# A change to a kernel

A Trainium2 kernel in raw Bass. Each change is traced through the code before it is run; then its result is given, and at the end why.

## The inputs

From the reference program:

~~~python
D_MODEL = 1024
BATCH = 1
SEQ = 512
DEPTH = 1
CONV_DIM = D_MODEL
CONV_KERNEL = 31
SSM_EXPAND = 2
SSM_DIM = SSM_EXPAND * D_MODEL
SSM_HEAD_DIM = 64
SSM_HEADS = SSM_DIM // SSM_HEAD_DIM
SSM_GROUPS = 4
SSM_STATE = 128
SSM_CONV = 4
SSM_CHUNK = 128
SSM_BC = 2 * SSM_GROUPS * SSM_STATE
FFN_DIM = 2816
FFN_CONV = 3
DN_ALPHA = (2 * DEPTH) ** 0.25
DN_BETA = (8 * DEPTH) ** -0.25
LN_EPS = 1e-5
RMS_EPS = 1e-5
IN_SIZES = (2 * CONV_DIM, SSM_DIM, SSM_DIM + SSM_BC, SSM_HEADS, D_MODEL, D_MODEL)
IN_DIM = sum(IN_SIZES)
DEPTH_2 = 2
N_META = 16
MIX_WIDTH = D_MODEL
ATTN_WIDTH = MIX_WIDTH // 2
CONV_WIDTH = MIX_WIDTH - ATTN_WIDTH
HEAD_DIM = 64
N_Q_HEADS = ATTN_WIDTH // HEAD_DIM
N_KV_HEADS = 2
GROUP = N_Q_HEADS // N_KV_HEADS
KV_WIDTH = N_KV_HEADS * HEAD_DIM
CONV_GROUPS = 8
CONV_K = 3
WINDOW = 128
BLOCK = 128
LEAD_PAD = BLOCK - N_META
ROPE_THETA = 500000.0
ROT_DIM = HEAD_DIM // 4
D_FF = 4 * D_MODEL
IN_WIDTH = ATTN_WIDTH + 2 * KV_WIDTH + 3 * CONV_WIDTH
def setup_inputs(seed=0):
    out = dict(first_inputs(seed))
    for name, value in second_inputs(seed + 1).items():
        if name != "x":
            out[name + "_2"] = value
    return out
def setup_inputs(seed=0):
    import zlib
    import numpy as np
    out = dict(_drawn_inputs(seed))
    spreads = {}
    factors = {'conv_dw_b': 4.177,
     'conv_ln_g': 3.74,
     'conv_ln_b': 7.72,
     'ssm_conv_b': 6.191,
     'ssm_d': 6.994,
     'ssm_norm_w': 3.715,
     'ffn_dw_b': 6.411,
     'sinks_2': 8.0}
    for name, (base, spread) in spreads.items():
        noise = np.random.default_rng([zlib.crc32(name.encode()), seed]).standard_normal(out[name].shape)
        drawn = base * np.exp(spread * noise) if base else spread * noise
        out[name] = __import__('jax').numpy.asarray(drawn.astype(out[name].dtype))
    for name, factor in factors.items():
        out[name] = (out[name] * factor).astype(out[name].dtype)
    return out
~~~

## The kernel

This version passes the check below. Parts that the changes do not touch are left out, as marked.

~~~python
import math
from contextlib import ExitStack
import numpy as np
import concourse.bass as bass
from concourse import mybir
F32 = mybir.dt.float32
F32R = mybir.dt.float32r
ALU = mybir.AluOpType
ACT = mybir.ActivationFunctionType
AX_X = mybir.AxisListType.X
P = 128
D = 1024
KD = D // P
# ... lines 14 to 16 left out
GROUPS, STATE, CHUNK = 4, 128, 128
CHUNKS = T // CHUNK
GH = HEADS // GROUPS
GP = GH // 2
XBC = SSM + 2 * GROUPS * STATE
XT, BT0, CT0, XBCT = SSM // P, SSM // P, SSM // P + GROUPS, XBC // P
# ... lines 23 to 29 stand in the diff
FFN = 2816
FT = FFN // P
ALPHA = 2.0 ** 0.25
LAYERS = 2
# ... lines 34 to 36 left out
L = T + META
# ... lines 38 to 48 left out
UNIT = 16 * P
class Stage:
    def __init__(self, name, u0, first_tiles, n, nm, nk):
        self.name, self.u0, self.z0, self.n, self.nm, self.nk = name, u0, first_tiles, n, nm, nk
    def slot(self, s):
        return (self.u0 + s) % 2
    def used(self, i, s):
        return (self.u0 + s) // 2 + i
def make_plan(device=False):
    plan, u, z = {}, 0, 0
    ahead = [("dt", 1, 1, KD), ("glu0", 1, 2, KD), ("xbc", XBCT // 2, 2, KD), ("z_glu", 4 * GROUPS - 1, 2, KD)]
    first = ahead if device else [("dt", 1, 1, KD), ("xbc", XBCT // 2, 2, KD), ("z_glu", 4 * GROUPS, 2, KD)]
    first += [("gate_b", KD // 2, 2, KD), ("ssm_out", KD, 1, XT), ("gate_a", KD // 2, 2, KD),
# ... lines 62 to 65 left out
    for name, n, nm, nk in first + [(f"{a}_{l}", n, nm, nk) for l in range(LAYERS) for a, n, nm, nk in layer]:
        plan[name] = Stage(name, u, z, n, nm, nk)
# ... lines 68 to 70 left out
PLAN, UNITS = make_plan()
WORK, _ = make_plan(True)
def _source():
    glu, z = [PLAN["z_glu"].u0 + 2 * j + j % 2 for j in range(KD)], [PLAN["z_glu"].u0 + 2 * j + 1 - j % 2 for j in range(KD)]
    order = [0, glu[0], *range(1, PLAN["z_glu"].u0)]
    for g in range(GROUPS):
        order += [glu[2 * g + 1], z[2 * g], z[2 * g + 1], *glu[2 * g + 2:2 * g + 3]]
    order += range(len(order), UNITS)
# ... lines 79 to 84 stand in the diff
    for name, n in [("ln_in_g", KD), ("ln_in_b", KD), ("conv_w", KD * TAPS), ("conv_b", KD), ("conv_ln_g", KD),
                    ("conv_ln_b", KD), ("ssm_w", XBCT * 4), ("ssm_b", XBCT), ("ssm_d", XT), ("ssm_norm", XT),
                    ("ln1_g", KD), ("ln1_b", KD), ("ffn_w", 2 * FT * 3), ("ffn_b", 2 * FT), ("ln2_g", KD),
# ... lines 88 to 95 left out
CONST1 = {"ident": 0, "ones": 128, "causal": 256, "last": 384}
# ... lines 97 to 99 left out
def build(nc, xT, metaT, wstream, cols_d, heads_d, const1_d, const2_d, acs_d, outT):
    ctx = ExitStack()
    with ctx:
        sems = {}
        def sem(name):
            sems[name] = ctx.enter_context(nc.semaphore(name))
            return sems[name]
        top = [1280]
        def fixed(name, n, dt=F32):
            at = top[0]
            top[0] += 4 * n + (-4 * n) % 256
            return nc.alloc_sbuf_tensor_at(name, [P, n], dt, offset=at)
# ... lines 112 to 117 stand in the diff
        ahi = fixed("ahi", KD * L, F32R)
        alo = fixed("alo", KD * L, F32R)
        mu, std, rstd = (nc.alloc_sbuf_tensor_at(name, [P, L], F32, offset=top[0] + 4 * L * j)
                         for j, name in enumerate(("mu", "std", "rstd")))
        R = top[0] + 12 * L + (-12 * L) % 256
        R_END = 228200 // 32 * 32
        def at(name, off, n, dt=F32, parts=P):
            assert R + off + 4 * n <= R_END, (name, R + off + 4 * n - R_END)
            return nc.alloc_sbuf_tensor_at(name, [parts, n], dt, offset=R + off)
        TB = 4 * T
# ... lines 128 to 143 left out
        dt_raw = at("dt_raw", ssd0, T, parts=32)
        acs_rows = at("acs_rows", ssd0 + TB, T, parts=32)
        a_diag = at("a_diag", ssd0 + 2 * TB, HEADS, parts=32)
        dtt = [at(f"dtt{s}", ssd0 + 3 * TB + 4 * P * s, P) for s in range(7)]
        heads = at("heads", ssd0 + 31 * TB, 8, parts=32)
# ... lines 149 to 169 left out
        gb = at("gb", ssd0 + 8 * TB, KD * T)
# ... lines 171 to 180 left out
        assert (2 * FT + 4 + KD) * TB <= H0
# ... lines 182 to 210 left out
        ya = at("ya", s0 + 5 * LB, 4 * L)
        rstd_sq = mu
        spare = [((e - 8 * UNIT) // 256 * 256, (e - 4 * UNIT) // 256 * 256) for e in ((KD + FFH) * LB, (KD + 2 * FFH) * LB)]
# ... lines 214 to 219 stand in the diff
            return PS[0:parts, b * 512 + off:b * 512 + off + n]
        def wide(b):
            return PS[:, b * 512:(b + 2) * 512].rearrange("p (a c) -> p a c", a=2)[:, :, 0:HALF]
        class Span:
            def __init__(self, meta):
                self.first, self.n, self.parts = (0, L, 2) if meta else (META, T, 1)
                self.width = self.n // self.parts
            def of(self, t, k):
                return t[:, k * L + self.first:(k + 1) * L]
            def half(self, t, k, h, stride=L):
                c = k * stride + self.first * (stride == L) + h * self.n // 2
# ... lines 231 to 233 left out
            def fit(self, ap):
                return split2(ap) if self.parts == 2 else ap
            def psum(self, b):
# ... lines 237 to 242 stand in the diff
                return stage.slot(u % 2) * 4
            if stage.nm == 1:
                return 4 + 2 * (u % 2)
            return 4 * ((u + stage.n // 2 - 1) % 2) if stage.nk == KD and stage.name[0] == "o" else 4 * (u % 2)
# ... lines 247 to 268 left out
        causal, last_row = const1[:, 256:384], const1[:, 384:512]
        const_in, params_in, meta_in, const2_in = sem("const_in"), sem("params_in"), sem("meta_in"), sem("const2_in")
        glu_lo = sem("glu0_half_lo")
# ... lines 272 to 277 stand in the diff
        turn = {"pool": sem("turn_pool")}
        class Counter:
            def __init__(self, s, base=0):
                self.sem, self.base = s, base
        def norm_sems(name, what="pe act dve hi lo"):
            return {a: sem(f"{name}_{a}") for a in what.split()}
        def after(eng, counter, value):
            eng.wait_ge(counter.sem, value + counter.base)
# ... lines 286 to 339 left out
        def hold(eng, s, value, who):
            if isinstance(s, Counter):
                s, value = s.sem, value + s.base
            if isinstance(value, int):
                assert value >= 0
                if value > 0:
                    eng.wait_ge(s, value)
            else:
                eng.wait_ge(s, value)
                eng.sem_inc(turn[who])
        def units(stage, body, first=0, end=None):
            for u in range(first, stage.n if end is None else end):
                body(u // 2, u % 2)
        @block.sync
        def _(sp):
            for j in range(X_PARTS):
                c = slice(j * KD // X_PARTS * T, (j + 1) * KD // X_PARTS * T)
# ... lines 357 to 366 stand in the diff
                                 ).then_inc(raw_in[s], 16)
            for u in range(UNITS // 2 * 2, UNITS):
                sp.wait_ge(lo_ready, u - 1)
                sp.dma_start(raw[u % 2][:, :], wstream[u]).then_inc(raw_in[u % 2], 16)
            last = span_of(LAYERS - 1)
            for h in range(2):
                for k in range(KD):
                    if pool_adds(h, k):
                        sp.wait_ge(yg_ok, XT + h * KD + k + 1)
                    else:
                        after(sp, layers[-1]["n_mpost"]["dve"], h * KD + k + 1)
                    sp.dma_start(outT[:, k, h * T // 2:(h + 1) * T // 2], last.half(hres, k, h)).then_inc(out_done, 16)
            sp.wait_ge(out_done, 32 * KD)
        @block.gpsimd
        def _(pool):
            def low(u):
                pool.wait_ge(hi_ready, u + 1)
                pool.wait_ge(lo_ready, u)
                nc.gpsimd.tensor_tensor(wlo[u % 2][:, :], raw[u % 2][:, :], whi[u % 2][:, :].bitcast(F32),
                                        ALU.subtract).then_inc(lo_ready, 1)
            half = slice(0, KD * P)
            pool.wait_ge(raw_in[1], 16)
# ... lines 389 to 392 left out
            pool.wait_ge(hi_ready, 1)
            nc.gpsimd.tensor_tensor(dt_block(wlo[0]), dt_block(raw[0]), dt_block(whi[0]).bitcast(F32), ALU.subtract
                                    ).then_inc(lo_ready, 1)
            half = slice(KD * P, UNIT)
            pool.wait_ge(hi_ready, 2)
            nc.gpsimd.tensor_tensor(wlo[1][:, half], raw[1][:, half], whi[1][:, half].bitcast(F32), ALU.subtract
                                    ).then_inc(lo_ready, 1)
            with pool.Fori(0, GROUPS) as g:
                def gated(j):
                    hold(pool, y_ok, g * GP + (j + 1), "pool")
                    hold(pool, zs_ok, 2 * g + (j // 2 + 1), "pool")
                    t = cut(xbc, g * (GP * T) + j * T, T)
# ... lines 405 to 410 stand in the diff
                    after(pool, n["sq"], k + 1)
                    nc.gpsimd.drain()
# ... lines 413 to 417 left out
            last = span_of(LAYERS - 1)
            for h in range(2):
                for k in range(KD if h == 0 else POOL_ADDS):
                    after(pool, layers[-1]["n_mpost"]["dve"], h * KD + k + 1)
                    r = last.half(hres, k, h)
                    nc.gpsimd.tensor_tensor(r, r, last.half(zres, k, h), ALU.add).then_inc(yg_ok, 1)
        @block.tensor
        def _(pe):
            def passes(out, w, blk, hi, lo, first, last):
                wh, wl = (t[:, blk * P:(blk + 1) * P] for t in w)
                n = len(out)
                for o, h in zip(out, hi):
                    nc.tensor.matmul(o, wh, h, start=first, stop=False)
                for o, h in zip(out, lo):
                    nc.tensor.matmul(o, wh, h, start=False, stop=False)
                for j in range(n):
# ... lines 434 to 448 stand in the diff
            def half_tile(stage, w, u, m, h, ks, hi, lo, span, stride, done=None):
                for k in ks:
                    mm = passes([bank(split_banks(stage, span, u) + 2 * m + h, span.n // 2)], w, m * stage.nk + k,
                                [span.half(hi, k, h, stride)], [span.half(lo, k, h, stride)], k == 0, k == stage.nk - 1)
                if done is not None:
                    mm.then_inc(done, 1)
            def linear(stage, hi, lo, width, parts=1, ready=None, together=0, hooks=None, amid=None,
                       end=None, stride=None, first=0, begun=0, behind=0):
                hooks, amid, end = hooks or {}, amid or {}, end or stage.n
                all_k = range(stage.nk)
                def unit(i, s):
                    claim(stage, i, s)
# ... lines 461 to 467 stand in the diff
                        for s in units:
                            for m in range(stage.nm):
                                tile(stage, hi, lo, width, parts, s, m, [k], None, stride, first)
                straight = max([2 if ready else 0] + [u + 1 for u in (*hooks, *amid)])
                straight = min(straight + straight % 2, end)
                for u in range(begun, straight):
                    i, s = u // 2, u % 2
                    if ready and u == 0:
# ... lines 476 to 479 left out
                        early((0,), range(together, behind or stage.nk))
                        if behind:
                            claim(stage, 0, 1)
                        for k in range(behind, stage.nk if behind else 0):
                            early((0,), [k])
                            early((1,), [k - behind])
                    elif (together or behind) and u == 1:
                        for m in range(stage.nm):
                            tile(stage, hi, lo, width, parts, 1, m, range(together or stage.nk - behind, stage.nk), None,
                                 stride, first)
# ... lines 490 to 563 left out
            def first_units(stage, w, n, span, amid):
                for h in range(2):
                    both = range(KD - 3 if h else KD if w[1] is not w2[stage.slot(1)] else 0)
                    orders = [(k, (0, 1)) for k in both] + [(k, (u,)) for u in range(2) for k in range(len(both), KD)]
                    for step, (k, us) in enumerate(orders):
                        after(pe, n["lo"], h * KD + k + 1)
                        for u in us:
                            if h == 0 and k == 0:
                                pe.wait_ge(lo_ready, stage.u0 + u + 1)
# ... lines 573 to 586 left out
            def unscaled(n, stage, span=every, end=None):
# ... lines 588 to 591 left out
                linear2(stage, ahi, alo, span, normed(n), 4, {1: sums}, {2: lambda: after(pe, n["std"], 1)}, end,
                        stride=L, first=span.first)
# ... lines 594 to 622 left out
            pe.wait_ge(lo_ready, 1)
            for k in range(KD):
                after(pe, n_in["lo"], k + 1)
                mm = dt_tile(k)
                if k == KD - 1:
                    mm.then_inc(unit_done, 1)
                tile(WORK["glu0"], ahi, alo, T, 1, 0, 0, [k])
            pe.wait_ge(lo_ready, 2)
# ... lines 631 to 654 left out
                tile(WORK["gate_b"], ahi, alo, T, 1, 0, m, range(KD), 4 + 2 * WORK["gate_b"].slot(0))
# ... lines 656 to 753 left out
            linear(WORK["ssm_out"], yn_hi, yn_lo, T, ready=lambda k: pe.wait_ge(ylo_ok, k + 1), behind=XT // 2)
# ... lines 755 to 764 left out
            for i in range(KD // 2):
                for t in range(2):
                    hold(pe, psum_free[0], (stage.u0 + 1) // 2 + 2 * i + (t - 1), "pe")
                    for s in range(2):
# ... lines 769 to 778 left out
                        mm.then_inc(unit_done, 1)
            shifted_rows(n_2, r2_ok, res2, sums_2)
            spin(11, 6)
            for l, y in enumerate(layers):
# ... lines 783 to 793 left out
                def part(u, m, ks=range(KD)):
                    if m == 0 and ks[0] == 0:
                        i, s = (u - 1) // 2, (u - 1) % 2
                        pe.wait_ge(lo_ready, stage.u0 + u + 1)
# ... lines 798 to 902 left out
                for h in range(2):
                    for u in (2, 3):
# ... lines 905 to 907 left out
                        for m in range(2):
                            half_tile(stage, w2[slot], u, m, h, range(KD), ahi, alo, span, L,
                                      (unit_done if m else tile0_done) if h else layer_sems["half_done"])
# ... lines 911 to 916 left out
                for h in range(2):
                    if h:
                        linear2(WORK[f"up{h}_{l}"], ahi, alo, span, stride=L, first=span.first)
# ... lines 920 to 923 left out
                sums_at = stage.slot(0) * 4 + 2 if span.parts == 2 else 1
                for h in range(2):
                    for u in (KD - 2, KD - 1):
# ... lines 927 to 929 left out
                        for ks in (range(FFH // 2), range(FFH // 2, FFH)):
                            half_tile(stage, w2[slot], u, 0, h, ks, f2hi, f2lo, span, span.n,
                                      (unit_done if h else layer_sems["half_done"]) if ks[0] else None)
                            if h and u == KD - 2 and ks[0] == 0:
# ... lines 934 to 937 left out
        def _(act):
# ... lines 939 to 941 left out
            def split_next(stage, i, s):
                if isinstance(i, int) and stage.u0 + 2 * i + s + 2 >= UNITS:
                    hold(act, unit_done, stage.u0 + s + 2 * i + 1, "act")
# ... lines 945 to 951 stand in the diff
                    split_next(stage, i, s)
                    body(i, s, stage.slot(s))
                units(stage, unit, first, end)
# ... lines 955 to 962 left out
            def ln_std(n, pe_odd=True):
                after(act, n["pe"], 1 + KD if pe_odd else 2)
                nc.scalar.activation(std[:, 0:P], bank(6, P), ACT.Sqrt, bias=col("eps5", 0), scale=1.0 / D
                                     ).then_inc(n["act"].sem, 1)
            def carried(n, dst, tiles=range(FIRST, KD)):
                for k in tiles:
                    c = slice(k * T, (k + 1) * T)
                    nc.scalar.activation(dst[:, c], alo[:, c].bitcast(F32), ACT.Copy, scale=ALPHA).then_inc(n["hi"].sem, 1)
# ... lines 971 to 979 left out
            def shifted_copies(n):
                after(act, n["pe"], 5)
                nc.scalar.activation(rstd[:, 0:T], bank(5), ACT.Copy).then_inc(n["act"].sem, 1)
                after(act, n["dve"], OFF)
                nc.scalar.activation(mu[:, 0:T], bank(4), ACT.Copy).then_inc(n["act"].sem, 1)
            def ln_out(n, src, g, b, func, dst, hi, tiles=range(KD), pe_odd=True, count=None):
                for k in tiles:
                    after(act, n["dve"], (summed(pe_odd) + 1 if count is None else count) + k + 1)
                    nc.scalar.activation(dst(k), src[:, k * T:(k + 1) * T], func, bias=col(b, k), scale=col(g, k))
                    if hi is not None:
                        drain()
                        nc.scalar.activation(hi[:, k * T:(k + 1) * T], dst(k), ACT.Copy).then_inc(n["hi"].sem, 1)
                    else:
# ... lines 993 to 1003 stand in the diff
                nc.scalar.activation(span.cols(sq3[q % 2], h), src, ACT.Square).then_inc(n["sq"].sem, 1)
            def root_half(n, nk, h, b, span):
                after(act, n["pe"], h + 1)
                nc.scalar.activation(span.cols(std, h), bank(b, span.n // 2), ACT.Sqrt, bias=col("eps6", 0),
                                     scale=1.0 / (nk * P)).then_inc(n["std"].sem, 1)
            def fold_half(post, n, g, k, h, span):
                after(act, post["dve"], h * KD + k + 1)
                nc.scalar.activation(span.half(ahi, k, h), span.half(hres, k, h), ACT.Copy, scale=col(g, k)
                                     ).then_inc(n["hi"].sem, 1)
# ... lines 1013 to 1017 left out
            def root(n, nk, b, span=every):
                after(act, n["pe"], 1)
                nc.scalar.activation(span.fit(std[:, 0:span.n]), span.psum(b), ACT.Sqrt, bias=col("eps6", 0),
                                     scale=1.0 / (nk * P)).then_inc(n["std"].sem, 1)
            def fold(n, g, k, span=every):
                t = span.of(hres, k)
                nc.scalar.activation(span.of(ahi, k), t, ACT.Copy, scale=col(g, k)).then_inc(n["hi"].sem, 1)
# ... lines 1025 to 1033 left out
            act.wait_ge(raw_in[0], 16)
            nc.scalar.activation(dt_block(whi[0]), dt_block(raw[0]), ACT.Copy).then_inc(hi_ready, 1)
            act.wait_ge(raw_in[1], 16)
            nc.scalar.activation(whi[1][:, KD * P:UNIT], raw[1][:, KD * P:UNIT], ACT.Copy).then_inc(hi_ready, 1)
# ... lines 1038 to 1045 left out
            def dt_exponential():
# ... lines 1047 to 1050 left out
                nc.scalar.activation(dtt[1][:, :], dtt[0][:, :], ACT.Exp, scale=-1.0).then_inc(dt_exp, 1)
                nc.scalar.activation(a_diag[:, :], const1[0:32, 0:32], ACT.Copy, scale=heads[:, 2:3]).then_inc(dt_exp, 1)
            stage = WORK["xbc"]
            def xbc_unit(i, s, slot):
                for m in range(2):
                    k = 4 * i + (2 * s + m)
                    nc.scalar.activation(cut(xbc, 2048 * i + (2 * s + m) * T, T), bank(2 * slot + m), ACT.Identity,
                                         bias=col("ssm_b", k), scale=col("ssm_w", 4 * k + 3)).then_inc(conv4_acc, 1)
# ... lines 1059 to 1069 left out
            nc.scalar.activation(acs_rows[:, :], bank(6, parts=32), ACT.Copy).then_inc(acs_out, 1)
            nc.scalar.activation(tok[:, 0:128], bank(4, P, P), ACT.Copy).then_inc(acs_out, 1)
# ... lines 1072 to 1083 left out
            def x_copy(g, j):
                nc.scalar.activation(x_slot[j % 2][:, :], cut(xbc, g * (GP * T) + j * T, T), ACT.Copy).then_inc(x_ok, 1)
            def group_start(g):
                nc.scalar.activation(b_slot[:, :], cut(xbc, g * T + BT0 * T, T), ACT.Copy).then_inc(b_ok, 1)
# ... lines 1088 to 1098 left out
            for g in range(GROUPS):
# ... lines 1100 to 1119 left out
                def head(q):
# ... lines 1121 to 1128 left out
                    for c in range(CHUNKS):
                        cs = slice(c * CHUNK, (c + 1) * CHUNK)
# ... lines 1131 to 1139 left out
                def bt_copy():
                    hold(act, bt_ps, g + 1, "act")
                    hold(act, st_ps, g, "act")
                    nc.scalar.activation(bt_sb[:, 0:384], bank(2, 384), ACT.Copy).then_inc(bt_ok, 1)
# ... lines 1144 to 1157 left out
                nc.scalar.activation(rstd[:, 0:1], ident[:, 0:1], ACT.Exp, scale=0.0)
# ... lines 1159 to 1175 left out
                    glu_unit(3)
            for s in range(2):
                act.wait_ge(acs_in[s], 16 * (HEADS // 2 + 1))
# ... lines 1179 to 1184 stand in the diff
                    o = nc.scalar.activation(dst[:, (2 * u + m) * T:(2 * u + m + 1) * T], bank(b + 2 * slot + m), ACT.Sigmoid)
                o.then_inc(psum_free[slot], 1)
            def y_high(tiles):
                for k in tiles:
                    act.wait_ge(y_normed, k + 1)
                    nc.scalar.activation(yn_hi[:, k * T:(k + 1) * T], xbc[:, k * T:(k + 1) * T], ACT.Copy
                                         ).then_inc(yhi_ok, 1)
            stage = WORK["gate_b"]
# ... lines 1193 to 1196 left out
            act.wait_ge(ss_ps, 1)
            nc.scalar.activation(rst[:, :], bank(4), ACT.Sqrt, bias=col("eps5", 0), scale=1.0 / (GP * P)
                                 ).then_inc(ss_std, 1)
# ... lines 1200 to 1214 stand in the diff
            gate(stage, 1, ga)
            ln_squares(n_conv, vout, pe_odd=False)
            gate(stage, 2, ga)
# ... lines 1218 to 1223 left out
            sigmoids(stage, 3, ga)
            def mix_unit(i, s, slot):
                for m in range(2):
                    hold(act, mix_ok, 4 * i + (2 * s + m + 1), "act")
                    c = 2048 * i + (2 * s + m) * T
                    nc.scalar.activation(cut(mixhi, c, T), cut(gb, c, T), ACT.Copy).then_inc(mixhi_ok, 1)
            evacuate(WORK["conv_out"], mix_unit)
# ... lines 1231 to 1242 left out
            def up_unit(i, s, slot):
                for m in range(2):
                    k = 2 * i + (s + m * FT)
                    hold(act, flo_ok, 2 * i, "act")
                    nc.scalar.activation(fg[s][m][:, :], bank(2 * slot + m), ACT.Identity, bias=col("ffn_b", k),
                                         scale=col("ffn_w", 3 * k + 2)).then_inc(fa_ok, 1)
# ... lines 1249 to 1251 left out
                nc.scalar.activation(cut(fhi, 2 * T * i + s * T, T), fg[s][1][:, :], ACT.Copy).then_inc(fhi_ok, 1)
# ... lines 1253 to 1257 left out
            last = stage_d.n - 1
# ... lines 1259 to 1271 left out
            for l, y in enumerate(layers):
# ... lines 1273 to 1277 left out
                for u in range(3):
# ... lines 1279 to 1282 left out
                    act.wait_ge(unit_done, stage.u0 + u + 1)
# ... lines 1284 to 1313 left out
                def token_rms(b):
# ... lines 1315 to 1318 left out
                    nc.scalar.activation(small[:, 48 + b:49 + b], small[:, 48 + b:49 + b], ACT.Sqrt, bias=col("eps6", 0),
                                         scale=1.0 / 512).then_inc(y["astd_ok"].sem, 1)
                def turned_y(b):
                    after(act, y["yt_ps"], b - n0 // 2 + 1)
                    t0_, skip = max(b * WIN - LEAD, 0), LEAD if b == 0 else 0
                    for j in range(4):
                        o = nc.scalar.activation(ya[:, j * L + t0_:j * L + t0_ + WIN - skip],
                                                 bank(far if b == NB - 1 else far + 3, WIN - skip, j * P + skip), ACT.Copy,
                                                 scale=col(f"attn_g_{l}", j))
# ... lines 1328 to 1357 left out
                for k in range(4):
                    nc.scalar.activation(span.of(ahi, k), span.of(ya, k), ACT.Copy
                                         ).then_inc(y["n_attn"]["hi"].sem, 1)
                for k in range(4):
                    after(act, y["n_conv"]["dve"], k + 1)
                    nc.scalar.activation(ahi[:, (4 + k) * L:(5 + k) * L], nv[k % 2][:, :], ACT.Copy
                                         ).then_inc(y["n_conv"]["hi"].sem, 1)
# ... lines 1365 to 1371 left out
                def out_half(u, h, m):
# ... lines 1373 to 1376 left out
                    else:
                        act.wait_ge(unit_done, stage.u0 + u + 1)
# ... lines 1379 to 1410 left out
                for h in range(2):
# ... lines 1412 to 1424 left out
                    def first_relus(s):
                        act.wait_ge(unit_done, stage.u0 + s + 1)
# ... lines 1427 to 1490 left out
        def _(dve):
            drain = nc.vector.drain
            v = nc.vector
            def low(s, n, after_pool=None):
                hold(dve, hi_ready, n + 1, "dve")
                if after_pool is not None:
                    dve.wait_ge(lo_ready, after_pool)
                v.tensor_tensor(wlo[s][:, :], raw[s][:, :], whi[s][:, :].bitcast(F32), ALU.subtract
                                ).then_inc(lo_ready, 1)
            def low_at(u, after_pool=False):
                low(u % 2, u, u if after_pool else None)
            def low_next(stage, i, s):
                low(stage.slot(s), 2 * i + (stage.u0 + s + 2))
            def tap(acc, ps, w, sh, n=T):
                return v.scalar_tensor_tensor(acc[:, sh:n], ps[:, 0:n - sh], w, acc[:, sh:n], ALU.mult, ALU.add)
            def layer_norm(n, src, hi, lo, each=None, pe_odd=True, units=(), late=None):
# ... lines 1507 to 1524 left out
                def act_low(k):
# ... lines 1526 to 1529 left out
                    v.tensor_tensor(lo[:, c], src[:, c], hi[:, c].bitcast(F32), ALU.subtract).then_inc(n["lo"].sem, 1)
# ... lines 1531 to 1565 left out
            def shifted_norm(n, src, lo, each, rows, copied):
# ... lines 1567 to 1589 left out
                def act_low(k):
                    after(dve, n["hi"], FIRST + k + 1)
                    c = slice(k * T, (k + 1) * T)
                    v.tensor_tensor(lo[:, c], src[:, c], ahi[:, c].bitcast(F32), ALU.subtract).then_inc(n["lo"].sem, 1)
# ... lines 1594 to 1610 left out
            def lows(n, k, src, first, span=every):
                after(dve, n["hi"], k + 1)
                v.tensor_tensor(span.of(alo, first + k), src, span.of(ahi, first + k).bitcast(F32), ALU.subtract
                                ).then_inc(n["lo"].sem, 1)
# ... lines 1615 to 1622 left out
            def low_spare(j, u):
                dve.wait_ge(hi_ready, u + 1)
                v.tensor_tensor(wx[j][1][:, :], raw[u % 2][:, :], wx[j][0][:, :].bitcast(F32), ALU.subtract
                                ).then_inc(lo_ready, 1)
# ... lines 1627 to 1631 left out
            def residual_half(n, g, span, h, hn, hg, beside):
# ... lines 1633 to 1635 left out
                def low_half(k):
                    if hn is not None:
                        after(dve, hn["hi"], h * KD + k + 1)
                        v.scalar_tensor_tensor(span.half(alo, k, h), span.half(hres, k, h), col(hg, k),
                                               span.half(ahi, k, h).bitcast(F32), ALU.mult, ALU.subtract
                                               ).then_inc(hn["lo"].sem, 1)
# ... lines 1642 to 1668 left out
            def fold(n, g, k, span):
                after(dve, n["hi"], k + 1)
                v.scalar_tensor_tensor(span.of(alo, k), span.of(hres, k), col(g, k), span.of(ahi, k).bitcast(F32),
                                       ALU.mult, ALU.subtract).then_inc(n["lo"].sem, 1)
# ... lines 1673 to 1700 left out
            def long_taps(tiles, a, b, start=None):
                for w in range(a, b) if start is None else [start + k for k in range(a, b)]:
                    drain()
                    for u in tiles:
                        src, acc = cut(vpad, u * VW + w, T), cut(vout, u * T, T)
                        wc = col("conv_w", u * TAPS + w)
                        if isinstance(w, int) and w == 0:
                            v.tensor_scalar(acc, src, wc, col("conv_b", u), ALU.mult, ALU.add)
                        else:
                            v.scalar_tensor_tensor(acc, src, wc, acc, ALU.mult, ALU.add)
# ... lines 1711 to 1779 left out
            late_tiles = [u for u in range(2, KD, 2)]
# ... lines 1781 to 1870 left out
            long_taps([KD - 1], TAPS_AT[1], LAST_TAPS[0])
# ... lines 1872 to 1877 left out
            low_next(stage, 2 * g, 1)
# ... lines 1879 to 1882 left out
            long_taps([KD - 1], *LAST_TAPS[0:2])
            y_out(3)
            low_next(stage, 2 * g + 1, 0)
# ... lines 1886 to 1888 left out
            stage_b = WORK["gate_b"]
            low_at(stage_b.u0 + 2)
            long_taps([KD - 1], *LAST_TAPS[1:3])
            dve.wait_ge(ss_std, 1)
            v.reciprocal(rst[:, :], rst[:, :]).then_inc(ss_rec, 1)
# ... lines 1894 to 1901 stand in the diff
            for k in range(XT):
                c = slice(k * T, (k + 1) * T)
                if k % GP == 0:
# ... lines 1905 to 1908 left out
                    y_low(k - 2)
            y_low(XT - 2)
            y_low(XT - 1)
# ... lines 1912 to 1931 stand in the diff
                add_up(vout[:, u * T:(u + 1) * T], vout_ok)
            low_at(stage_a.u0 + 2)
            low_at(stage_a.u0 + 3)
            layer_norm(n_conv, vout, chi, clo, pe_odd=False, units=(stage_a.u0 + 4,), late=(4, stage_a.u0 + 5))
            stage_c = WORK["conv_out"]
            def mix_unit(i, s):
                slot = stage_c.slot(s)
                g = stage_c.u0 + s + 1
                for m in range(2):
# ... lines 1941 to 1943 left out
                    else:
                        hold(dve, unit_done, 2 * i + g, "dve")
# ... lines 1946 to 1949 left out
                    v.tensor_tensor(cut(gb, c, T), cut(gb, c, T), cut(ga, c, T), ALU.add).then_inc(mix_ok, 1)
                low_next(stage_c, i, s)
                for m in range(2):
                    c = 2048 * i + (2 * s + m) * T
                    hold(dve, mixhi_ok, 4 * i + (2 * s + m + 1), "dve")
                    v.tensor_tensor(cut(mixlo, c, T), cut(gb, c, T), cut(mixhi, c, T).bitcast(F32), ALU.subtract
# ... lines 1956 to 1958 left out
            def w_o_tile(k):
# ... lines 1960 to 1962 left out
                else:
                    dve.wait_ge(unit_done, stage_w.u0 + u + 1)
# ... lines 1965 to 2025 left out
            def down_tile(k):
# ... lines 2027 to 2032 left out
                dve.wait_ge(unit_done, 2 * k + stage_d.u0 + 2)
# ... lines 2034 to 2055 left out
            for l, y in enumerate(layers):
# ... lines 2057 to 2066 left out
                w2 = f"conv2_w_{l}"
# ... lines 2068 to 2091 left out
                def gated(j):
                    dve.wait_ge(unit_done, stage.u0 + 4 + j)
# ... lines 2094 to 2105 left out
                def b_gate(j):
# ... lines 2107 to 2109 left out
                    else:
                        dve.wait_ge(unit_done, stage.u0 + u + 1)
# ... lines 2112 to 2267 left out
                for u in range(KD - 2):
                    slot = stage.slot(u % 2)
                    dve.wait_ge(unit_done, stage.u0 + u + 1)
# ... lines 2271 to 2277 left out
                def zadd(u, h):
                    if h:
                        dve.wait_ge(unit_done, stage.u0 + u + 1)
# ... lines 2281 to 2320 left out
def _stream(i):
# ... lines 2322 to 2328 left out
    gate_a, gate_b = (_blocks(w_in[:, o[j]:o[j + 1]]) for j in (4, 5))
# ... lines 2330 to 2332 left out
    def pairs(stage, b, order=None):
# ... lines 2334 to 2443 left out
~~~

## The check

Each version is built for the chip and then run in the instruction-level simulator with its race detector on. The run must end, and the outputs must be finite and agree with the reference within bounds. A version can fail by a data race, a semaphore race, a deadlock, NaN or inf, wrong values, a read of memory that it has not written, or a refusal by the build. The simulator fills memory that was never written with NaN and refuses most reads of bytes that still belong to an earlier tile.

## Change 1, to the kernel above

~~~diff
--- before.py
+++ after.py
@@ -23,7 +23,7 @@
 TAPS = 31
 TAPS_AT = [0, 4, 5, 8, 9, 11, 13, 16, 31]
 LAST_TAPS = [9, 13, 16]
-LOWS_AT = (3, 10)
+OUT_TAPS = (0, 8, 16, 22, 28)
 TAPS_GATE = 3
 FIRST_TAPS = 3
 POOL_ADDS = 5
@@ -79,6 +79,7 @@
     assert sorted(order) == list(range(UNITS))
     return order
 SOURCE = _source()
+CAST0, CASTS = WORK["ssm_out"].u0, 6
 COLS = {}
 def _place_cols():
     at = 0
@@ -112,6 +113,7 @@
         const1 = fixed("const1", N1)
         cols = fixed("cols", NCOLS + 8)
         scrap = iter(8 * [cols[:, NCOLS + j:NCOLS + j + 1] for j in range(8)])
+        raw_at = [top[0], top[0] + 4 * UNIT]
         raw = [fixed(f"raw{s}", UNIT) for s in range(2)]
         whi = [fixed(f"whi{s}", UNIT, F32R) for s in range(2)]
         wlo = [fixed(f"wlo{s}", UNIT, F32R) for s in range(2)]
@@ -214,6 +216,8 @@
         spare.append(((KD + 2 * FFH) * LB, s0 + 3 * LB + (-s0 - 3 * LB) % 256))
         wx = [(at(f"whx{j}", o, UNIT, F32R), at(f"wlx{j}", o1, UNIT, F32R)) for j, (o, o1) in enumerate(spare)]
         w2 = [(whi[j], wlo[j]) for j in range(2)]
+        w_raw = tuple(nc.alloc_sbuf_tensor_at(f"w_raw_{a}", [P, UNIT], F32R, offset=raw_at[j]) for j, a in enumerate(("hi", "lo")))
+        w3 = [w_raw, w2[CAST0 % 2], w2[(CAST0 + 1) % 2]]
         assert a0 + 16384 + 2048 * NB <= s0 and s0 + 9 * LB <= H0, (a0, s0, H0)
         PS = ctx.enter_context(nc.psum_tensor("PS", [P, 8 * 512], F32))
         def bank(b, n=512, off=0, parts=P):
@@ -237,6 +241,12 @@
                 return wide(b) if self.parts == 2 else bank(b)
             def tile(self, slot, m):
                 return self.psum((slot * 2 + m) * self.parts)
+        def by_cast(u):
+            return CAST0 <= u < CAST0 + CASTS
+        def weights(u):
+            return w3[(u - CAST0) % 3] if by_cast(u) else w2[u % 2]
+        def raw_loads(u):
+            return 16 * (u // 2 + 1 - (CASTS // 2 if u >= CAST0 + CASTS else 0))
         every = Span(True)
         def split_banks(stage, span, u):
             if span.parts == 2:
@@ -272,6 +282,7 @@
         x_in_s = [sem(f"x_loaded{j}") for j in range(X_PARTS)]
         raw_in = [sem(f"raw_in{s}") for s in range(2)]
         hi_ready, lo_ready = sem("whi_ready"), sem("wlo_ready")
+        cast_in = [sem(f"cast_in{j}") for j in range(3)]
         unit_done, tile0_done = sem("unit_done"), sem("tile0_done")
         psum_free = [sem(f"psum_free{s}") for s in range(2)]
         out_done = sem("out_done")
@@ -357,10 +368,12 @@
                 sp.dma_start(x_in[:, c], xT[:, c]).then_inc(x_in_s[j], 16)
             sp.dma_start(raw[1][:, :], wstream[SOURCE[1]]).then_inc(raw_in[1], 16)
             sp.dma_start(raw[0][:, 0:KD * P], wstream[SOURCE[0]][:, 0:KD * P]).then_inc(raw_in[0], 16)
-            for u in range(2, WORK["gate_b"].u0 + 1):
+            for u in (*range(2, CAST0), CAST0 + CASTS):
                 sp.wait_ge(lo_ready, u - 1)
+                if u == CAST0 + CASTS:
+                    sp.wait_ge(unit_done, CAST0 + CASTS - 2)
                 sp.dma_start(raw[u % 2][:, :], wstream[SOURCE[u]]).then_inc(raw_in[u % 2], 16)
-            with sp.Fori((WORK["gate_b"].u0 + 1) // 2, UNITS // 2) as i:
+            with sp.Fori((CAST0 + CASTS + 1) // 2, UNITS // 2) as i:
                 for s in range(2):
                     sp.wait_ge(lo_ready, 2 * i + s - 1)
                     sp.dma_start(raw[s][:, :], wstream[bass.ds(2 * i + s, 1)].rearrange("a p n -> (a p) n")
@@ -405,6 +418,23 @@
                     nc.gpsimd.tensor_tensor(t, t, zs[j][:, :], ALU.mult).then_inc(yg_ok, 1)
                 for j in range(GP):
                     gated(j)
+            def cast(j):
+                if j == 0:
+                    pool.wait_ge(lo_ready, CAST0)
+                else:
+                    pool.wait_ge(unit_done, CAST0 + j - 2)
+                nc.gpsimd.dma_start(w3[j % 3][0][:, :], wstream[CAST0 + j]).then_inc(cast_in[j % 3], 16)
+            def added(j):
+                pool.wait_ge(hi_ready, CAST0 + j + 1)
+                nc.gpsimd.dma_start(w3[j % 3][1][:, :], wstream[CAST0 + j], accum_op=ALU.add
+                                    ).then_inc(cast_in[j % 3], 16)
+            cast(0)
+            cast(1)
+            added(0)
+            added(1)
+            for j in range(2, CASTS):
+                cast(j)
+                added(j)
             def add_squares(n, span):
                 a = acc2[:, 0:span.n]
                 for k in range(1, KD):
@@ -434,15 +464,20 @@
                     mm = nc.tensor.matmul(out[j], wl, hi[j], start=False, stop=last)
                 return mm
             def claim(stage, i, s):
-                hold(pe, lo_ready, stage.u0 + s + 1 + 2 * i, "pe")
+                if by_cast(stage.u0 + 2 * i + s):
+                    j = stage.u0 + 2 * i + s - CAST0
+                    pe.wait_ge(cast_in[j % 3], 32 * (j // 3 + 1))
+                    pe.sem_inc(lo_ready, 1)
+                else:
+                    hold(pe, lo_ready, stage.u0 + s + 1 + 2 * i, "pe")
                 hold(pe, psum_free[stage.slot(s)], stage.used(i, s), "pe")
-            def tile(stage, hi, lo, width, parts, s, m, ks, base=None, stride=None, first=0):
+            def tile(stage, hi, lo, width, parts, s, m, ks, base=None, stride=None, first=0, i=0):
                 slot = stage.slot(s)
                 base = slot * 2 * parts if base is None else base
                 out = [bank(base + m * parts + h, width) for h in range(parts)]
                 for k in ks:
                     cs = [k * (stride or width * parts) + first + h * width for h in range(parts)]
-                    mm = passes(out, w2[slot], m * stage.nk + k, [hi[:, c:c + width] for c in cs],
+                    mm = passes(out, weights(stage.u0 + 2 * i + s), m * stage.nk + k, [hi[:, c:c + width] for c in cs],
                                 [lo[:, c:c + width] for c in cs], k == 0, k == stage.nk - 1)
                 if ks[-1] == stage.nk - 1:
                     mm.then_inc(tile0_done if m < stage.nm - 1 else unit_done, 1)
@@ -461,7 +496,7 @@
                     for m in range(stage.nm):
                         if m and isinstance(i, int) and 2 * i + s in amid:
                             amid[2 * i + s]()
-                        tile(stage, hi, lo, width, parts, s, m, all_k, None, stride, first)
+                        tile(stage, hi, lo, width, parts, s, m, all_k, None, stride, first, i)
                 def early(units, ks):
                     for k in ks:
                         ready(k)
@@ -945,7 +980,7 @@
                     return
                 slot = stage.slot(s)
                 hold(act, unit_done, stage.u0 + s + 1 + 2 * i, "act")
-                hold(act, raw_in[slot], 16 * i + 16 * ((stage.u0 + s) // 2 + 2), "act")
+                hold(act, raw_in[slot], raw_loads(stage.u0 + 2 * i + s + 2), "act")
                 nc.scalar.activation(whi[slot][:, :], raw[slot][:, :], ACT.Copy).then_inc(hi_ready, 1)
             def evacuate(stage, body, first=0, end=None):
                 def unit(i, s):
@@ -993,11 +1028,11 @@
                         drain()
                         fold(layers[0]["n_pre"], "mix_pre_0", k)
             def split_spare(j, u):
-                act.wait_ge(raw_in[u % 2], 16 * (u // 2 + 1))
+                act.wait_ge(raw_in[u % 2], raw_loads(u))
                 nc.scalar.activation(wx[j][0][:, :], raw[u % 2][:, :], ACT.Copy).then_inc(hi_ready, 1)
             def split_unit(u, done):
                 act.wait_ge(unit_done, done)
-                act.wait_ge(raw_in[u % 2], 16 * (u // 2 + 1))
+                act.wait_ge(raw_in[u % 2], raw_loads(u))
                 nc.scalar.activation(whi[u % 2][:, :], raw[u % 2][:, :], ACT.Copy).then_inc(hi_ready, 1)
             def square_half(n, q, h, src, span):
                 after(act, n["acc"], q - 1)
@@ -1179,6 +1214,10 @@
             def gate(stage, u, dst):
                 split_next(stage, u // 2, u % 2)
                 sigmoids(stage, u, dst)
+            def negated(j):
+                act.wait_ge(cast_in[j % 3], 32 * (j // 3) + 16)
+                hi, lo = w3[j % 3]
+                nc.scalar.activation(lo[:, :], hi[:, :].bitcast(F32), ACT.Copy, scale=-1.0).then_inc(hi_ready, 1)
             def sigmoids(stage, u, dst, b=0):
                 slot = stage.slot(u % 2)
                 for m in range(2):
@@ -1200,15 +1239,26 @@
             sigmoids(stage, 0, gb, 4)
             gate(stage, 1, gb)
             y_high(range(0, 3))
-            gate(stage, 2, gb)
+            negated(0)
+            act.wait_ge(unit_done, stage.u0 + 3)
+            sigmoids(stage, 2, gb)
             y_high(range(3, 9))
-            gate(stage, 3, gb)
+            negated(1)
+            act.wait_ge(unit_done, stage.u0 + 4)
+            sigmoids(stage, 3, gb)
             y_high(range(9, XT))
+            negated(2)
             def ssm_out_unit(i, s, slot):
                 hold(act, ring_used, 2 * i, "act")
                 nc.scalar.activation(ring[s][:, :], bank(2 * slot), ACT.Copy).then_inc(psum_free[slot], 1)
                 drain().then_inc(ring_ok, 1)
-            evacuate(WORK["ssm_out"], ssm_out_unit)
+            stage = WORK["ssm_out"]
+            for u in range(CASTS - 2):
+                act.wait_ge(unit_done, stage.u0 + u + 1)
+                ssm_out_unit(u // 2, u % 2, stage.slot(u % 2))
+                if u + 3 < CASTS:
+                    negated(u + 3)
+            evacuate(stage, ssm_out_unit, CASTS - 2)
             stage = WORK["gate_a"]
             conv_out = (vout, "conv_ln_g", "conv_ln_b", ACT.Silu, lambda k: vout[:, k * T:(k + 1) * T], chi)
             gate(stage, 0, ga)
@@ -1894,8 +1944,6 @@
             low_at(stage_b.u0 + 3)
             long_taps(late_tiles, 0, TAPS_GATE)
             def y_low(k):
-                if k in LOWS_AT:
-                    low_at(stage_b.u0 + 4 + LOWS_AT.index(k))
                 dve.wait_ge(yhi_ok, k + 1)
                 c = slice(k * T, (k + 1) * T)
                 v.tensor_tensor(yn_lo[:, c], xbc[:, c], yn_hi[:, c].bitcast(F32), ALU.subtract).then_inc(ylo_ok, 1)
@@ -1912,20 +1960,21 @@
             v.memset(acc1[:, :], 0.0)
             for u in (0, 1, 3, 5):
                 add_up(vout[:, u * T:(u + 1) * T], vout_ok)
-            n = (TAPS - TAPS_GATE) // 4
-            assert 4 * n + TAPS_GATE == TAPS
             stage_s = WORK["ssm_out"]
             for i in range(0, KD // 2):
+                n, w = OUT_TAPS[i + 1] - OUT_TAPS[i], OUT_TAPS[i] + TAPS_GATE
                 for s in range(2):
-                    w0, w1 = (n + 1) // 2 * s, n if s else (n + 1) // 2
-                    low_next(stage_s, i, s)
-                    long_taps(late_tiles, w0, w0 + 2, n * i + TAPS_GATE)
+                    if 2 * i + s + 2 == CASTS:
+                        dve.wait_ge(lo_ready, CAST0 + CASTS)
+                    if 2 * i + s + 2 >= CASTS:
+                        low_next(stage_s, i, s)
+                    long_taps(late_tiles, s * n // 2, s * n // 2 + 2, w)
                     hold(dve, ring_ok, 2 * i + (s + 1), "dve")
                     t = cut(gb, 2 * T * i + s * T, T)
                     v.tensor_tensor(t, t, ring[s][:, :], ALU.mult).then_inc(ring_used, 1)
-                    long_taps(late_tiles, w0 + 2, w1, n * i + TAPS_GATE)
-                    w = LAST_TAPS[2] + 2 * (2 * i + s)
-                    long_taps([KD - 1], w, min(w + 2, TAPS))
+                    long_taps(late_tiles, s * n // 2 + 2, (s + 1) * n // 2, w)
+                    last = LAST_TAPS[2] + 2 * (2 * i + s)
+                    long_taps([KD - 1], last, min(last + 2, TAPS))
             stage_a = WORK["gate_a"]
             drain()
             for u in (*late_tiles, KD - 1):
~~~

### Trace

1. The hunks in order.
- `LOWS_AT` gives way to `OUT_TAPS`.
- `CAST0` is the first unit of `ssm_out` (written C below), and `CASTS = 6`.
- `raw_at` records the offsets of `raw0` and `raw1`.
- `w_raw_hi` and `w_raw_lo` are F32R tensors over `raw[0]` and `raw[1]`; `w3` is a ring of three weight pairs.
- `by_cast`, `weights`, `raw_loads` are new helpers.
- Three semaphores `cast_in` are added.
- SP skips units C to C+5, loads C+6 by hand, and its `Fori` starts later.
- Pool issues `cast` and `added` DMAs.
- PE `claim` waits on `cast_in` and raises `lo_ready`; `tile` takes `i`.
- ACT's `raw_in` waits use `raw_loads`; `negated` is new; `gate_b` units 2, 3 and `ssm_out` units 0 to 3 lose `split_next`.
- DVE drops six `low` calls and redistributes the taps.

2. The value of C. Device plan: dt 1, glu0 1, xbc `XBCT // 2` = 24/2 = 12, z_glu 15, so `gate_b.u0` = 29 if the omitted lines 68 to 70 add `n`. The old loop start `(29 + 1) // 2` = 15 gives unit 30, directly after the last hand-loaded unit 29, which agrees. C = 29 + 4 = 33, odd. So `w3 = [w_raw, w2[1], w2[0]]`; units 33 and 36 use `w_raw`, 34 and 37 use `w2[1]`, 35 and 38 use `w2[0]`. From unit 33 on `SOURCE[u] = u`, since the reordered part has 2 + 12 + 15 = 29 entries.

3. SP and `raw_loads`. SP loads 2 to 32, then 39, then `Fori(20, ...)` from unit 40. Skipped are 33, 35, 37 on `raw_in[1]` and 34, 36, 38 on `raw_in[0]`, three each, matching `CASTS // 2`. `raw_loads(39)` = 16·(19+1−3) = 272; odd loads 1 to 31 are 16, plus unit 39 makes 17·16 = 272. `raw_loads(40)` = 16·18; even loads 0 to 32 are 17, plus one. In `split_next` the old value was 16·(i + (u0+s)//2 + 2), and the new one for u+2 is the same before the subtraction. `u >= ...` needs an integer `i`; the printed `units` loops over `range`, the printed `gate` passes integers, and the other callers are left out.

4. Does unit 39 overwrite `raw[1]` (`w_raw_lo`) too early? Its last user is unit 36; the wait `unit_done >= C + 4` = 37 means unit 36 is finished. Unit 40 writes `raw[0]` later in SP's order, behind the same wait and `lo_ready >= 39`. Both are closed.

5. Pool's casts. The DMA page of the Trainium skill says a float32r destination always casts and that cast and accumulate are SWDGE features, so the GpSimd queue is the legal one. `cast(0)` waits `lo_ready >= 33`: the low of unit 32 is done, reading `raw[0]`, and the low of unit 31 on `raw[1]` before it. `cast(1)` writes `whi[1]`, last used by unit 31, and waits `unit_done >= 32`. `cast(2)` writes `whi[0]`, used by unit 32, waits 33. `cast(3)` writes `w_raw_hi`, used by unit 33, waits 34. `cast(5)` waits 36, unit 35. Each covers its predecessor. With `behind = 8`, unit 33 finishes in `early((0,), [k])` at k = 15 without needing j ≥ 2, so no cycle arises there.

6. `negated` and `added`. `negated(j)` waits `cast_in >= 32·(j//3) + 16`, writes `lo = −hi`, raises `hi_ready`. The old `gate(stage, 2)` and `gate(stage, 3)` split units 33 and 34, so `hi_ready` stands at 33 before `negated(0)` and 33+j+1 after `negated(j)`, which `added(j)` awaits. `cast_in[0]` goes 16, 32, 48, 64: `cast(0)`, then `added(0)` behind `negated(0)`, then `cast(3)` behind unit 33, which claimed 32. No two DMAs fly on one semaphore. The write of `lo` follows the cast, so it inherits the cast's wait. `negated(0)` overwrites `raw[1]`, freed by `lo_ready >= 33`. The accumulate yields W − hi, rounded to F32R, the same quantity the DVE subtract formed; on accumulate combined with cast the Trainium skill does not say more.

7. Cycles on ACT. `negated(0)` needs the low of unit 32, `low_at(stage_b.u0 + 3)`, which needs only `hi_ready >= 33` from `gate(stage, 1)`; DVE's `y_low` waits come after it. `negated(1)` needs unit 31 done, already awaited with `stage.u0 + 3` = 32. `negated(2)` needs `cast(2)`, behind `added(0)`, `added(1)` and `unit_done >= 33`, all reachable. In the loop, u = 0 waits 34, and `negated(3)` needs `cast(3)`, waiting 34 behind `added(2)`. u = 2 gives `negated(5)`; u = 3 gives none. `hold(act, ring_used, 2 * i)` is as before. The removed `split_next` waits on `unit_done` are all restored explicitly.

8. Which weights does PE use? `linear` has `ready`, so `straight` = 2; units 0 and 1 go through `early` and the `u == 1` branch with default `i = 0`, giving units 33 and 34 correctly. Later units pass `i` through `unit`. Lines 490 to 563, which drive them, are left out. PSUM slots still use `stage.slot`.

9. The count of `lo_ready`. It stands at 33 after DVE's last low; PE adds one per claim, reaching 39 after six. Is PE's first `sem_inc` ordered after DVE's 33rd increment? It follows `cast_in[0] >= 32`, behind `cast(0)`, behind `lo_ready >= 33`. DVE waits `lo_ready >= 39` at 2i+s = 4 before the low of unit 39, so value 40 is DVE's alone, and waits 38 and 39 by SP are met by PE's fifth and sixth increments only. PE's sixth claim needs `psum_free` and `cast_in[2] >= 64`; `negated(5)` follows `ssm_out_unit` for u = 2, which needs `ring_used >= 2`, given by DVE at i = 0, and u = 3 likewise. The increment precedes the `psum_free` hold. DVE's wait at i = 2 therefore blocks nothing it depends on.

10. The return to `w2`. Unit 39 is split by `evacuate(..., 4)` after `unit_done >= 38` into `whi[1]`, last used by unit 37: closed. Unit 40 goes into `whi[0]` after `unit_done >= 39`, unit 38. DVE's lows follow `hi_ready` 40 and 41, so `wlo[1]` and `wlo[0]` are free. `raw[1]` and `raw[0]` are rewritten under their own names by SP before these reads.

11. Aliased names. PE reads `w_raw_hi` after `cast` wrote it under that name, and `w_raw_lo` after `negated` and `added`; the accumulate's read follows `negated`'s full write. No space is added.

12. Taps. `OUT_TAPS` gives n = 8, 8, 6, 6 and w = 3, 11, 19, 25. For n = 8: s = 0 covers 0–2, 2–4; s = 1 covers 4–6, 6–8. For n = 6: 0–2, 2–3, then 3–5, 5–6. The last tap is 25 + 5 = 30, so 3 to 30 are each covered once. `last` runs 16 to 30 as before.

13. Weighing. No printed line shows a fault. The riskiest access is `added`, an accumulating DMA into F32R over `raw[1]`, closed by `pool.wait_ge(hi_ready, CAST0 + j + 1)` before it and `pe.wait_ge(cast_in[j % 3], ...)` after it. Residual doubt lies with the builder's acceptance of that DMA and its numeric result, and with omitted lines. The forecast is a pass.

Verdict before the run: it passes the check (chance of passing: 72 in 100).

### Result

The version passed the check. It also gave the right result on a Trainium2 chip.

## Why change 1 passed

A near version failed with a data race:

~~~text
RaceCondition: Single-core race (core 0)
WRITE(raw1_52) without proper synchronization with prior op READ(w_raw_lo_169) which is PE instruction #2091, but this WRITE is only synchronized with PE instructions through #2040. The current op is SDMA packets on HWDGE queue of SP (qSPDynamicHW) engines 0,1,2,3,4,5,6,7,8,9,10,11,12,13,14,15 (#37 on engine 0).
Prior Instruction I-2766 :  PE Matmult out=[dt.float32@PS_set:[[4096, 128], [1, 512]]] in=[dt.float32r@yn_hi_93_set:[[8192, 128], [1, 512]], dt.float32r@w_raw_lo_169_set:[[2048, 128], [1, 128]]] start_tensor_calc=False stop_tensor_calc=False tile_size=(128, 128) tile_position=(0, 0) 
[cut]
~~~

From that version to this one:

~~~diff
--- before.py
+++ after.py
@@ -371,4 +371,6 @@
             for u in (*range(2, CAST0), CAST0 + CASTS):
                 sp.wait_ge(lo_ready, u - 1)
+                if u == CAST0 + CASTS:
+                    sp.wait_ge(unit_done, CAST0 + CASTS - 2)
                 sp.dma_start(raw[u % 2][:, :], wstream[SOURCE[u]]).then_inc(raw_in[u % 2], 16)
             with sp.Fori((CAST0 + CASTS + 1) // 2, UNITS // 2) as i:
~~~

The weak point is the alias. `w_raw_hi` and `w_raw_lo` sit at `raw_at[0]` and `raw_at[1]`, the bytes of `raw0` and `raw1`, and `w3[0]` serves units `CAST0` and `CAST0 + 3`. SP's first load after the cast block, unit `CAST0 + CASTS`, goes into `raw[u % 2]`. The message shows this is `raw1`.

Before the change, `sp.wait_ge(lo_ready, u - 1)` freed the buffer, because `lo_ready` was raised when the subtract, on DVE or for some units on Pool, had finished reading `raw`. For cast units, `claim` raises it with `pe.sem_inc(lo_ready, 1)`. The Trainium skill's page "PSUM — Partial Sum Buffer" states that an increment on a sequencer instruction, such as a trailing `nop`, can fire while earlier matmuls are only dispatched. So `lo_ready >= CAST0 + 5`, reached at the fifth claim, says nothing about completion of unit `CAST0 + 3`.

The near version had only that wait. Its message names the pair: `WRITE(raw1_52)` from the SP queue against `READ(w_raw_lo_169)` by matmul I-2766. That matmul is likely of unit `CAST0 + 3`.

The line `sp.wait_ge(unit_done, CAST0 + CASTS - 2)` closes it. `unit_done` is raised by `mm.then_inc` on a unit's last matmul, matmuls complete in order, and value `CAST0 + 4` means unit `CAST0 + 3` is done. The next load, into `raw[0]`, is issued behind the same wait.

The trace in hindsight. Step 4 decided it: it named the overwrite of `raw[1]` and the `unit_done` wait of 37 that closes it. Step 2's C = 33 rested on left-out lines; the message's `raw1` confirms its odd parity. Steps 3 and 8 rested on left-out callers of `split_next` and of `unit`. Step 13 ranked `added` as the riskiest access; the near version's run shows a fault at step 4's access, and a version without `added`'s waits was not run. The pass and the chip run settle the doubts of steps 6 and 13 on the accumulating DMA into F32R.

To carry over. When a staging buffer is aliased as a matmul operand, check that the next DMA into it is issued behind a wait, direct or passed on by another engine, on a semaphore raised by the `then_inc` of the last reading matmul, of a later matmul or of a drain after it. A value of a count that the change now raises by `sem_inc` on PE, without a wait or drain before it that covers the matmuls reading the buffer, no longer proves the buffer is free.
